# A change to a kernel

A Trainium2 kernel in raw Bass. Each change is traced through the code before it is run; then its result is given, and at the end why.

## The inputs

From the reference program:

~~~python
D_MODEL = 1024
BATCH = 1
SEQ = 512
DEPTH = 1
MEM_TOKENS = 256
N_MEM_HEADS = 4
DH_MEM = 128
MEM_WIDTH = N_MEM_HEADS * DH_MEM
N_DIFF_HEADS = 8
DH_DIFF = 64
DIFF_Q_WIDTH = N_DIFF_HEADS * 2 * DH_DIFF
DIFF_V_WIDTH = N_DIFF_HEADS * 2 * DH_DIFF
Q_BLOCK = 128
POOL_WINDOWS = (2, 4, 8, 16)
POOL_GROUPS = len(POOL_WINDOWS)
POOL_GROUP_WIDTH = 128
POOL_WIDTH = POOL_GROUPS * POOL_GROUP_WIDTH
N_BRANCHES = 3
IN_COLS = 2 * DIFF_Q_WIDTH + DIFF_V_WIDTH + POOL_WIDTH + MEM_WIDTH + N_BRANCHES * D_MODEL
D_FF = 2816
CONV_WIDTH = 3
NORM_EPS = 1e-6
DEPTH_2 = 2
GRID_W = 64
CTX_LEN = 256
HEAD_DIM = 64
ROPE_THETA = 10000.0
EPS = 1e-6
NEG_INF = -1e30
ATTN_SCALE = HEAD_DIM ** -0.5
A_HEADS = 8
A_KV_HEADS = 2
B_HEADS = 8
B_KV_HEADS = 2
B_WINDOW = 128
C_WIDTH = 512
C_CONV = 31
D_HEADS = 8
NA_KH = 8
NA_KW = 16
A_Q = A_HEADS * HEAD_DIM
A_KV = A_KV_HEADS * HEAD_DIM
B_Q = B_HEADS * HEAD_DIM
B_KV = B_KV_HEADS * HEAD_DIM
D_W = D_HEADS * HEAD_DIM
EVEN_IN = sum(EVEN_WIDTHS)
def setup_inputs(seed=0):
    out = dict(first_inputs(seed))
    for name, value in second_inputs(seed + 1).items():
        if name != "x":
            out[name + "_2"] = value
    return out
def setup_inputs(seed=0):
    import zlib
    import numpy as np
    out = dict(_drawn_inputs(seed))
    spreads = {}
    factors = {'lambda_k1': 3.181,
     'lambda_q2': 3.335,
     'norm_mem': 8.0,
     'conv_b': 3.311,
     'ctx_2': 5.928,
     'mod_b_2': 8.0,
     'norm_g_2': 8.0,
     'a_q_gain_2': 8.0,
     'a_k_gain_2': 8.0,
     'b_sink_2': 8.0,
     'c_dw_b_2': 42.828,
     'c_ln_g_2': 22.424,
     'c_ln_b_2': 57.481,
     'd_rpb_2': 8.0}
    for name, (base, spread) in spreads.items():
        noise = np.random.default_rng([zlib.crc32(name.encode()), seed]).standard_normal(out[name].shape)
        drawn = base * np.exp(spread * noise) if base else spread * noise
        out[name] = __import__('jax').numpy.asarray(drawn.astype(out[name].dtype))
    for name, factor in factors.items():
        out[name] = (out[name] * factor).astype(out[name].dtype)
    return out
~~~

## The kernel

This version passes the check below. Parts that the changes do not touch are left out, as marked.

~~~python
# ... lines 1 to 3 stand in the diff
import concourse.bass as bass
from concourse import mybir
from concourse.alu_op_type import AluOpType as ALU
F32 = mybir.dt.float32
F32R = mybir.dt.float32r
ACT = mybir.ActivationFunctionType
AX = mybir.AxisListType.X
P = 128
EPS = 1e-6
D_MODEL, SEQ, MEM, CTX = 1024, 512, 256, 256
DT = D_MODEL // P
NB = SEQ // P
CB = CTX // P
ALL = CTX + SEQ
# ... lines 18 to 23 left out
HEAD = 64
# ... lines 25 to 29 left out
MOD_COLS = 256
# ... lines 31 to 36 left out
    at, places = 0, {}
# ... lines 38 to 52 left out
def shape_tables():
# ... lines 54 to 76 left out
    q_col, k_col, _, used = near_columns()
# ... lines 78 to 91 left out
        self.at = {e: n + 1 for n, e in enumerate(self.events)}
# ... lines 93 to 96 left out
    def by(self, *event):
        event = event if len(event) > 1 else event[0]
        assert self.n < len(self.events) and self.events[self.n] == event, (self.name, event, self.events[self.n:self.n + 2])
        self.n += 1
        return self.sem, 1
ONE = lambda n: [1] * n
GATED_POOL = [1, 1, 2] * 4
JOBS = [("up_", ONE(4)), ("q", ONE(8)), ("k", ONE(8)), ("v", [0, 4] * 4), ("pg", GATED_POOL), ("qm", ONE(4)), ("km", ONE(4)),
# ... lines 105 to 109 left out
BY_ACT = dict(up_="-A-A", q="A" * 8, k="A" * 8, v="A" * 16, pg="AA--" * 4, qm="-A-A", km="-A-A", vm="-A-A", agt="AA--" * 4,
              mg="AA--" * 4, wo="A" * 8, dn="A" * 8, qA="AAAA", qB="AAAA", u0="--AA", u1="--AA", dq="AAAA", dk="AAAA",
              dv="A" * 12)
BY_DVE = dict(up_="D-D-", qm="D-D-", km="D-D-", vm="D-D-", qB="DDDD", wo2="D" * 8, u0="DD--", u1="DD--", cg="DDDD", wo3="D" * 8)
NORMS = ("h", "mem", "mix", "h2", "ffn", "hx0", "hx1", "c1", "final")
MOD_CHUNKS = 3 * D_MODEL // MOD_COLS
# ... lines 116 to 120 left out
def build(nc, a):
    PE, ACTE, DVE, POOL, SP = nc.tensor, nc.scalar, nc.vector, nc.gpsimd, nc.sync
# ... lines 123 to 125 left out
        at = base[0]
# ... lines 127 to 131 left out
    xT = sb("x_T", [P, DT, SEQ])
    hhi, hlo = sb("h_hi", [P, DT, SEQ], F32R), sb("h_lo", [P, DT, SEQ], F32R)
# ... lines 134 to 138 left out
    ones = sb("ones", [P, P])
# ... lines 140 to 145 left out
    modT = sb("mod_T", [P, 2, 24, 2])
# ... lines 147 to 160 left out
    def bank(b, n=512, off=0, parts=P):
        return ps[0:parts, b * 512 + off:b * 512 + off + n]
# ... lines 163 to 194 left out
    ahi, alo = put("a_hi", [P, DT, SEQ], F32R), put("a_lo", [P, DT, SEQ], F32R)
# ... lines 196 to 236 left out
    cT = nc.alloc_sbuf_tensor_at("ctx_T", [P, DT, CTX], F32, offset=R0)
# ... lines 238 to 307 left out
    for n, at in WORK_AT.items():
# ... lines 309 to 313 left out
    acc, asq = {}, {}
    for n, at in SUM_AT.items():
        put = region(at)
        acc[n] = put(f"sum_{n}", [P, SEQ])
        asq[n] = [put(f"sum_square_{n}{i}", [P, SEQ]) for i in range(2)]
# ... lines 319 to 327 left out
    first_chunk, n_chunks, chunk_last, round_after, n_tiles = {}, 0, [], {}, {}
    for job, ends in JOBS:
        first_chunk[job], u = n_chunks, 0
# ... lines 331 to 362 left out
    chunk_hi = signal("chunk_hi", range(n_chunks))
    chunk_lo = signal("chunk_lo", range(n_chunks))
    tile_done = signal("tile_done", [e for job, _ in JOBS for e in each(job, n_tiles[job])])
    freed_act = signal("freed_act", taken(BY_ACT))
    freed_dve = signal("freed_dve", taken(BY_DVE))
# ... lines 368 to 383 left out
    squared = signal("squared", [e for n in ("h2", "hx0", "layer", "c1", "final") for e in each(n, DT)])
    summed = signal("summed", [(n, t) for n in ("mix", "down", "layer", "c1", "final")
                               for t in range(n == "c1", DT - (n != "c1"))])
    last_square = signal("last_square", ("mix", "down"))
    h2_summed = signal("h2_summed", range(1, DT))
    cleared = signal("cleared", ["mix", "down", "layer", "final"])
    sqsum = signal("sqsum", [(n, t) for n in NORMS[2:] for t in (range(DT) if n == "hx0" else (DT - 1,))])
# ... lines 391 to 398 left out
    n_hi = signal("n_hi", [e for n in ("h", "mem") + applied for e in each(n, DT)])
    n_lo = signal("n_lo", [e for n in ("h", "mem") + applied for e in each(n, DT)])
    c_scaled = signal("c_scaled", range(DT))
# ... lines 402 to 407 left out
    qa_ctx_taken = signal("qa_ctx_taken", range(4))
    again_ctx_landed = nc.alloc_semaphore("ctx_again_landed")
    x_added = signal("x_added", each("mix", DT) + each("ffn", DT))
# ... lines 411 to 448 left out
    mod_set = signal("mod_set", mods)
# ... lines 450 to 542 left out
    def ring_bank(name, u):
        return BANK[name, u]
    def wait_bank(name, u):
        if BEFORE[name, u]:
            for s in EMPTIED[BEFORE[name, u]]:
                PE.wait_ge(*s)
# ... lines 549 to 562 left out
        return CTX if name in ("mem", "c0", "c1") else SEQ
# ... lines 564 to 567 left out
    FF = D_FF
    SOURCES = dict(
# ... lines 570 to 578 left out
        up=[c for i in range(FF // 256) for h in (0, FF) for c in at_cols(a["w_up"][0], h + 256 * i, h + 256 * i + 256)],
        dn=[c for t in range(8) for k in range(3)
            for c in at_cols(a["w_down"][0], P * t, P * t + P, P, 8 * k * P, min(8 * k + 8, FT) * P)],
        qA=at_cols(ev, 0, 512), qB=at_cols(ev, 1280, 1792), kA=at_cols(ev, 512, 640), vA=at_cols(ev, 640, 768), kB=at_cols(ev, 1792, 1920), vB=at_cols(ev, 1920, 2048),
        ag=at_cols(ev, 768, 1280), bg=at_cols(ev, 2048, 2560), wo2=at_cols(a["ev_w_out_2"][0], 0, 1024),
        u0=at_cols(od, 0, 256) + at_cols(od, 512, 768), u1=at_cols(od, 256, 512) + at_cols(od, 768, 1024),
        dq=at_cols(od, 1536, 2048), dk=at_cols(od, 2048, 2560), dv=at_cols(od, 2560, 3072), dg=at_cols(od, 3072, 3584),
        cg=at_cols(od, 1024, 1536), wo3=at_cols(a["od_w_out_2"][0], 0, 1024))
    CHUNKS = [c for job, _ in JOBS for c in SOURCES[job]]
# ... lines 588 to 644 left out
    def pool_squares():
        total = wdiag["h2"][:]
        for t in range(1, DT):
            POOL.wait_ge(*squared("h2", t))
            if t >= 2:
                POOL.wait_ge(*h2_summed(t - 1))
            POOL.tensor_tensor(total, total, wsq["h2"][t % 2][:], ALU.add).then_inc(*h2_summed.by(t))
# ... lines 652 to 654 left out
    def gpsimd_program():
        means = pool_windows()
        for c in range(n_chunks):
# ... lines 658 to 663 left out
            POOL.tensor_tensor(wlo[:, p, 0:n], raw[:, p, 0:n], f(whi[:, p, 0:n]), ALU.subtract).then_inc(*chunk_lo.by(c))
# ... lines 665 to 672 left out
            for at, heads_ in (("dq", (0, 1)), ("dk", (2, 3)), ("dg", (4, 5))):
                if c == first_chunk[at] + 2:
                    for head in heads_:
                        pool_bias(head)
            if 0 <= c - first_chunk["dg"] - 3 < 4:
                pool_gate_odd(c - first_chunk["dg"] - 3)
            if c == first_chunk["dg"] + 3:
                for head in (6, 7):
                    pool_bias(head)
    def chunk_views(c):
        _, kt, n = CHUNKS[c]
        return [t[:, c % PLACES, 0:kt * n].rearrange("p (k n) -> p k n", k=kt) for t in (whi, wlo)]
    def pair_views(c):
        assert c % 2 == 0
        return [t[:, c % PLACES:c % PLACES + 2, :].rearrange("p s (k n) -> p k s n", k=DT) for t in (whi, wlo)]
    def mm3(out, whi_, wlo_, xhi_, xlo_, first, last, flip=False):
        for n, (w, x) in enumerate(((wlo_, xhi_), (whi_, xlo_), (whi_, xhi_))):
# ... lines 690 to 695 stand in the diff
    def pe_tile(job, u, xs, hi, lo, kt, ready=None, order=None):
        b = ring_bank(job, u)
        wait_bank(job, u)
        for n, (xh, xl, tok_) in enumerate(xs):
            for i, k in enumerate(order or range(kt)):
                if ready:
                    ready(n, k)
                ins = mm3(bank(b + (1 if job == "vB" else 4) * n, tok_), hi[:, k], lo[:, k], xh[:, k, 0:tok_], xl[:, k, 0:tok_],
# ... lines 704 to 708 left out
        ins.then_inc(*tile_done.by(job, u))
        yield
    def pe_gemm(job, xs, ready=None, after_tile=None, first=0, order=None, tiles=None):
        for u in range(first, tiles or len(SOURCES[job])):
            c = first_chunk[job] + u
            PE.wait_ge(*chunk_lo(c))
            hi, lo = chunk_views(c)
            for _ in pe_tile(job, u, xs, hi, lo, DT, ready if u == 0 else None, order):
                yield
            if after_tile:
                after_tile(u)
    def pe_gated_branch(job, bx, kt, before_branch, ready):
        for j in range(4):
            c = first_chunk[job] + len(SOURCES[job]) // 4 * j
            for i in range(2):
                PE.wait_ge(*chunk_lo(c + i))
                hi, lo = chunk_views(c + i)
# ... lines 726 to 729 left out
            for i in range(2):
                n = c + 2 + (i if kt == DT else 0)
                PE.wait_ge(*chunk_lo(n))
                hi, lo = [w[:, :, (i * P if kt < DT else 0):(i * P if kt < DT else 0) + P] for w in chunk_views(n)]
                for _ in pe_tile(job, 4 * j + 2 + i, bx, hi, lo, kt, ready if j == i == 0 else None):
                    yield
    def pe_gemm_tokens(job, lhs, after_pair=None):
        for p in range(len(SOURCES[job]) // 2):
            c = first_chunk[job] + 2 * p
            PE.wait_ge(*chunk_lo(c + 1))
            hi, lo = pair_views(c)
# ... lines 741 to 751 left out
    def act_take(job, evict, long=lambda u: False):
# ... lines 753 to 759 left out
    def dve_take(job, evict, long=lambda u: False):
# ... lines 761 to 778 left out
    def act_copy(job, u, dst, src, scale=1.0):
        ACTE.wait_ge(*tile_done(job, u))
        ACTE.activation(dst, src, ACT.Copy, scale=scale).then_inc(*freed_act.by(job, u))
    def dve_copy(job, u, dst, src, scale=None):
# ... lines 783 to 787 left out
    def run(steps):
        for _ in steps:
            pass
    X = [(hhi, hlo, SEQ)]
# ... lines 792 to 798 left out
        dst, n, at, scale = T_COPIED[job]
# ... lines 800 to 804 left out
        dst, n, at, scale = T_COPIED[job]
# ... lines 806 to 809 left out
    def act_tokens(job, dst, every=False):
# ... lines 811 to 823 left out
    def pe_ctx_back(t):
        b, at = ctx_back_bank(t)
        for k in range(CB):
            ins = PE.transpose(bank(b, P, at + k * P), cin2[:, k, t * P:(t + 1) * P], ident[:])
        ins.then_inc(*fm_turned.by("c", t))
    def act_ctx_back(t):
        b, at = ctx_back_bank(t)
        ACTE.wait_ge(*fm_turned("c", t // 2 * 2 + 1))
        ACTE.activation(cT[:, t, :], bank(b, CTX, at), ACT.Copy).then_inc(*fm_act.by("c", t))
# ... lines 833 to 839 left out
    def act_token_to_split(name, hi, n, gain=None):
# ... lines 841 to 847 left out
    def dve_token_to_split(name, hi, lo, n, gain=None):
# ... lines 849 to 886 left out
    def pe_sum_of_sum(name, sum_, last):
        PE.wait_ge(*last)
        nb = tokens(name) // P
        for b in range(nb):
            ins = PE.matmul(bank(sum_bank(name), 1, b), sum_[:, b * P:(b + 1) * P], ones[:, 0:1], start=b == 0, stop=True,
                            skip_group_check=True)
        ins.then_inc(*sqsum.by(name, DT - 1))
    def pe_sum_and_last(name, of, waits):
        for n, (rows, wait) in enumerate(zip((acc[of], asq[of][(DT - 1) % 2]), waits)):
            PE.wait_ge(*wait)
            for b in range(NB):
                ins = PE.matmul(bank(7, 1, b), rows[:, b * P:(b + 1) * P], ones[:, 0:1], start=n == b == 0, stop=n == 1,
                                skip_group_check=True)
        ins.then_inc(*sqsum.by(name, DT - 1))
# ... lines 901 to 913 left out
    def pe_spread(name, b):
        PE.wait_ge(*rstd(name))
        nb = tokens(name) // P
        for k in range(nb):
            ins = PE.matmul(bank(b, P, k * P), statistics(name)[1][:, k:k + 1].to_broadcast([P, P]), ident[:])
        ins.then_inc(*spread.by(name))
# ... lines 920 to 925 left out
    def act_apply(name, hi, shift_of=None, beside=lambda t: None):
        n = tokens(name)
        to, of = orders(name)
        for t in range(DT):
            beside(t)
            ACTE.wait_ge(*n_scaled(name, t))
            if shift_of is None:
                ACTE.activation(hi[:, t, 0:n], wtmp[name][t % 3][:], ACT.Copy).then_inc(*n_hi.by(name, t))
            else:
                ACTE.activation(to(hi[:, t, 0:n]), of(wtmp[name][t % 3][:]), ACT.Identity,
                                bias=shift_of(t)).then_inc(*n_hi.by(name, t))
    def dve_apply(name, src, hi, lo, b, gain_of, shift_of=None):
        n = tokens(name)
        to, of = orders(name)
        def low(t):
            DVE.wait_ge(*n_hi(name, t))
            h = f(hi[:, t, 0:n])
            if shift_of is None:
                DVE.tensor_tensor(lo[:, t, 0:n], wtmp[name][t % 3][:], h, ALU.subtract).then_inc(*n_lo.by(name, t))
            else:
                DVE.scalar_tensor_tensor(to(lo[:, t, 0:n]), of(wtmp[name][t % 3][:]), shift_of(t), to(h), ALU.add,
                                         ALU.subtract).then_inc(*n_lo.by(name, t))
        DVE.wait_ge(*spread(name))
        for t in range(DT):
            if t >= 3:
                DVE.wait_ge(*n_lo(name, t - 3))
            DVE.scalar_tensor_tensor(wtmp[name][t % 3][:], src[:, t, :], gain_of(t), bank(b, n), ALU.mult,
                                     ALU.mult).then_inc(*n_scaled.by(name, t))
            if t:
                low(t - 1)
        low(DT - 1)
# ... lines 957 to 1030 left out
    def act_rms_of_rows(name, src, b, landed):
        rms_, _ = statistics(name)
# ... lines 1033 to 1120 left out
        for _ in range(4):
# ... lines 1122 to 1139 left out
        for _ in range(4):
# ... lines 1141 to 1150 left out
        for _ in range(4):
# ... lines 1152 to 1163 left out
    def pe_attention(x_, us, probs, probsT, before=lambda s: None):
        n = len(us)
        for s in range(n + 4):
# ... lines 1167 to 1177 left out
            if s < n:
# ... lines 1179 to 1182 left out
                for off, w, q_, k_ in u["scores"]:
                    ins = PE.matmul(ps[:, b * 512 + off:b * 512 + off + w], q_, k_, start=True, stop="added" not in u,
                                    skip_group_check="added" in u)
                for off, w, q_, k_ in u.get("added", ()):
                    ins = PE.matmul(ps[:, b * 512 + off:b * 512 + off + w], q_, k_, start=False, stop=True,
                                    skip_group_check=True)
# ... lines 1189 to 1205 left out
    def dve_attention(x_, us, probsT, scale=1.0, before=lambda s: None):
        n = len(us)
        for s in range(n + 4):
# ... lines 1209 to 1238 left out
            if 0 <= s - 2 < n:
                t, u = s - 2, us[s - 2]
                half = (u["n"] // P + 1) // 2 * P
                _, total, inv, esink = unit_stats(t)
# ... lines 1243 to 1254 left out
    def act_attention(x_, us, probs, probsT, scale=1.0, before=lambda s: None):
        n = len(us)
        for s in range(n + 4):
            if s < n:
                before(s)
            if 0 <= s - 1 < n:
                t, u, b = s - 1, us[s - 1], score_bank(x_, s - 1)
                neg_max, total, _, esink = unit_stats(t)
# ... lines 1263 to 1293 left out
        at, kinds = chained["dve"], mod_kinds(layer, m)
# ... lines 1295 to 1422 left out
    def act_gated_branch(job, after=lambda u: None, before_branch=lambda: None):
# ... lines 1424 to 1437 left out
    def dve_gated_branch(job, after=lambda u: None, before_branch=lambda: None):
# ... lines 1439 to 1538 left out
    def pe_branches():
        def before(s):
            if s == 0:
# ... lines 1542 to 1546 left out
                PE.wait_ge(*freed_dve("vm", 2))
        PE.wait_ge(*d_maxed(N_D - 1))
        PE.wait_ge(*d_copied(N_D - 1))
        at = pe_gated_branch("agt", [(ahi, alo, SEQ)], DT, lambda: pe_token_to_split(
            "ao", lambda t, k: qT[:, t, k * P:(k + 1) * P], DT, lambda t: head_scaled(t)),
            lambda n, k: PE.wait_ge(*ts_lo("ao", k)))
        for _ in range(5):
# ... lines 1554 to 1558 left out
    def act_branches():
# ... lines 1560 to 1562 left out
        at = act_gated_branch("agt", before_branch=lambda: act_token_to_split("ao", ahi, DT, subg))
        for _ in range(5):
            next(at)
        weave(at, act_attention("mem", mem_units, mprobs, mprobsT), 27, 20)
        def split(u):
            if u % 4 >= 2:
                t = u // 4 * 2 + u % 2
                if t == 0:
                    ACTE.wait_ge(*tile_done("agt", 15))
                ACTE.wait_ge(*mixed("mg", t))
                ACTE.activation(ahi[:, t, :], mixT[:, t, :], ACT.Copy, scale=0.5).then_inc(*mx_hi.by(t))
        run(act_gated_branch("mg", split, lambda: act_token_to_split("om", bhi, MEM_HEADS)))
    def dve_branches():
# ... lines 1576 to 1582 left out
        at = dve_gated_branch("agt", before_branch=lambda: dve_token_to_split("ao", ahi, alo, DT, subg))
        for _ in range(5):
            next(at)
        weave(at, dve_attention("mem", mem_units, mprobsT), 27, 20)
        def split(u):
            t = u // 4 * 2 + u % 2
            DVE.wait_ge(*mx_hi(t))
            DVE.scalar_tensor_tensor(alo[:, t, :], mixT[:, t, :], 0.5, f(ahi[:, t, :]), ALU.mult,
                                     ALU.subtract).then_inc(*mx_lo.by(t))
        run(dve_gated_branch("mg", split, lambda: dve_token_to_split("om", bhi, blo, MEM_HEADS)))
# ... lines 1593 to 1607 stand in the diff
            ins = PE.transpose(bank(ring_bank("x", t), P, k * P), xin2[:, k, t * P:(t + 1) * P], ident[:])
        ins.then_inc(*x_back.by(t))
    def act_mix():
        def evict(u):
            b = bank(ring_bank("wo", u))
            ACTE.wait_ge(*tile_done("wo", u))
            if u == DT - 1:
                ACTE.wait_ge(*summed("mix", u - 2))
                ACTE.activation(asq["mix"][u % 2][:], b, ACT.Square).then_inc(*last_square.by("mix"))
                ACTE.activation(yT[:, u, :], b, ACT.Copy).then_inc(*freed_act.by("wo", u))
                return
            ACTE.activation(yT[:, u, :], b, ACT.Copy)
            if u >= 2:
                ACTE.wait_ge(*summed("mix", u - 2))
            else:
                ACTE.wait_ge(*cleared("mix"))
            ACTE.activation(asq["mix"][u % 2][:], b, ACT.Square).then_inc(*freed_act.by("wo", u))
# ... lines 1625 to 1628 left out
        for t in range(DT):
            ACTE.wait_ge(*x_added("mix", t))
            ACTE.activation(hhi[:, t, :], xT[:, t, :], ACT.Identity, scale=col("norm_ffn_pre", t),
                            bias=zero1).then_inc(*n_hi.by("h2", t))
# ... lines 1633 to 1635 left out
            ACTE.activation(square[:], xT[:, t, :], ACT.Square).then_inc(*squared.by("h2", t))
# ... lines 1637 to 1640 left out
        ACTE.wait_ge(*spread("h2"))
        ACTE.activation(up_scale[:], bank(5), ACT.Copy).then_inc(*scale_set.by(0))
    def dve_mix():
        dve_clear("mix")
        for u in range(DT - 1):
            DVE.wait_ge(*freed_act("wo", u))
            dve_add_square("mix", u)
        dve_rstd("mix")
        DVE.wait_ge(*spread("mix"))
        for t in range(DT + 2):
            if t < DT:
                if t >= 2:
                    DVE.wait_ge(*x_added("mix", t - 2))
                dve_step(DVE.scalar_tensor_tensor(wtmp["mix"][t % 2][:], yT[:, t, :], col("norm_mix_post", t), bank(6),
                                                  ALU.mult, ALU.mult))
            if 1 <= t <= DT:
                DVE.wait_ge(dve_chain, chained["dve"] - (t < DT))
                DVE.wait_ge(*x_back(t - 1))
                DVE.tensor_tensor(xT[:, t - 1, :], bank(ring_bank("x", t - 1)), wtmp["mix"][(t - 1) % 2][:],
                                  ALU.add).then_inc(*x_added.by("mix", t - 1))
            if t >= 2:
                DVE.wait_ge(*n_hi("h2", t - 2))
                DVE.scalar_tensor_tensor(hlo[:, t - 2, :], xT[:, t - 2, :], col("norm_ffn_pre", t - 2),
                                         f(hhi[:, t - 2, :]), ALU.mult, ALU.subtract).then_inc(*n_lo.by("h2", t - 2))
        dve_rstd("h2")
        DVE.wait_ge(*scale_set(0))
    UP_FIRST = 3
    def pe_up_first():
        views = [chunk_views(first_chunk["up"] + u) for u in range(UP_FIRST)]
# ... lines 1670 to 1680 stand in the diff
    C_TURNS = {(20, 1): 0, (20, 3): 1, (20, 5): 2, (21, 1): 3, (21, 3): 4, (21, 5): 5, (22, 1): 6, (22, 3): 7}
    C_CHUNKS = {20: (0, 1, 2), 21: (3, 4, 5), 22: (6, 7)}
# ... lines 1683 to 1692 stand in the diff
            hi, lo = chunk_views(first_chunk["dn"] + c)
            if kk == 0:
                wait_bank("dn", u)
            for k in range(min(8, FT - 8 * kk)):
                kf = 8 * kk + k
                if u == 0:
                    PE.wait_ge(*ffn_lo(kf))
                ins = mm3(bank(ring_bank("dn", u)), hi[:, k, :], lo[:, k, :], fhi[:, kf, :], flo[:, kf, :], kf == 0,
                          kf == FT - 1)
                if (c, k) in C_TURNS:
                    pe_c_turn(C_TURNS[c, k])
# ... lines 1704 to 1717 stand in the diff
        else:
            PE.wait_ge(*c_scaled(t - 2))
        for k in range(CB):
            ins = PE.transpose(bank(6 + t % 2, P, k * P), cin[:, k, t * P:(t + 1) * P], ident[:])
        ins.then_inc(*c_turned.by(t))
    def pe_qa_ctx(u):
        c = first_chunk["qA"] + u
        PE.wait_ge(*chunk_lo(c))
        hi, lo = chunk_views(c)
        if u == 0:
            PE.wait_ge(*mod_set(1, MOD_LATE - 1))
        if u >= 2:
            PE.wait_ge(*qa_ctx_taken(u - 2))
        for k in range(DT):
            if u == 0:
                PE.wait_ge(*c_lo(k))
            ins = mm3(bank(4 + u % 2, CTX), hi[:, k, :], lo[:, k, :], chi[:, k, :], clo[:, k, :], k == 0, k == DT - 1)
            if k == DT - 1:
                ins.then_inc(*qa_ctx.by(u))
            yield
# ... lines 1738 to 1793 left out
    def act_c_rms():
        rms_, _ = statistics("c0")
# ... lines 1796 to 1825 left out
            DVE.wait_ge(*tile_done("up", n))
# ... lines 1827 to 1853 left out
        DVE.wait_ge(*tile_done("up", 43))
# ... lines 1855 to 1873 left out
    def shift(layer, cond_):
        return lambda t: modT[:, layer, t, cond_:cond_ + 1]
    def modulated_gain(layer, cond_):
        return lambda t: gsc[:, 2 * layer + cond_, t:t + 1]
# ... lines 1878 to 1882 left out
    def pe_rope(x_, n):
# ... lines 1884 to 1886 left out
        if x_ == "A":
            PE.wait_ge(*(freed_act("qA", n) if n < 4 else qk_ready("keys")))
            PE.wait_ge(*qk_ready("rotate"))
        turn = rotq if x_ == "A" and n < 4 else rotm
        PE.matmul(bank(ROPE_BANK[x_, n]), turn[:], ROPED[x_, n][:, CTX:]).then_inc(*rope_turned.by(x_, n))
    def dve_rope(x_, n):
# ... lines 1893 to 1905 left out
        DVE.tensor_tensor(s, s, w, ALU.add).then_inc(*roped.by(x_, n))
# ... lines 1907 to 1911 left out
    def act_keys_values(x_, u):
        job = "kv"[u] + x_
# ... lines 1914 to 1916 left out
        ACTE.wait_ge(*tile_done(job, 0))
        ACTE.activation(dst[:, CTX:], bank(b), ACT.Copy)
        ACTE.activation(dst[:, 0:CTX], bank(7 if job == "vB" else 4 + b, CTX), ACT.Copy).then_inc(*kv_taken.by(x_, u))
        act_round(first_chunk[job] + 3)
    def act_values(x_, b):
        ACTE.wait_ge(*v_turned(x_))
        for n in range(2):
            first, last = 4 * n, min(4 * n + 4, ALL // P)
# ... lines 1925 to 1955 stand in the diff
            if k == DT - 1:
                ins.then_inc(*tile_done.by("qA", u))
        for k in range(DT // 2):
# ... lines 1959 to 1964 stand in the diff
                pe_ctx_back(2 * u + 4)
                pe_ctx_back(2 * u + 5)
            for k in range(DT // 2, DT):
                PE.wait_ge(*n_lo("hx0", k))
# ... lines 1969 to 1982 left out
        def rope(n):
            PE.wait_ge(*(freed_act("qB", n) if n < 4 else kv_taken("B", 0)))
# ... lines 1985 to 1987 left out
        at = pe_gemm("vA", XC)
# ... lines 1989 to 1992 left out
        at = pe_gemm("kB", XC)
# ... lines 1994 to 1999 left out
        at = pe_gemm("qB", XC)
# ... lines 2001 to 2015 left out
        at = pe_gemm("vB", XC)
# ... lines 2017 to 2022 left out
        return pairs_
    def act_even_projections():
        def take_ctx(u):
            ACTE.wait_ge(*qa_ctx(u))
# ... lines 2027 to 2039 stand in the diff
                act_ctx_back(2 * u + 5)
            ACTE.wait_ge(*tile_done("qA", u))
            ACTE.activation(qT3["A"][:, u, CTX:], bank(ring_bank("qA", u)), ACT.Copy).then_inc(*freed_act.by("qA", u))
        run(act_take("qA", evict_a))
        ACTE.dma_start(band[:], a["t_band"]).then_inc(band_landed, 16)
        ACTE.wait_ge(*freed_act("qA", 3))
        for n in range(4):
            act_step(ACTE.activation(sq_tile[n][:], A_tiles[n], ACT.Square))
            act_after()
            ACTE.activation(A_tiles[n][:, 0:CTX], A_tiles[n][:, 0:CTX], ACT.Identity, scale=qgain,
# ... lines 2050 to 2053 left out
        ACTE.activation(qinv, bank(6, 48), ACT.Sqrt, bias=eps, scale=1.0).then_inc(*qk_rms.by("queries"))
# ... lines 2055 to 2062 left out
        at = act_take("qB", lambda u: act_copy("qB", u, qT3["B"][:, u, CTX:], bank(ring_bank("qB", u)), HEAD ** -0.5))
# ... lines 2064 to 2072 left out
    def dve_gains(layer):
        DVE.wait_ge(*mod_set(layer, (MOD_CHUNKS, MOD_LATE)[layer] - 1))
        for cn in range(2):
            g0 = places["norm_g_2"] + layer * DT
            ins = DVE.scalar_tensor_tensor(gsc[:, 2 * layer + cn, :], modT[:, layer, DT:2 * DT, cn], 1.0,
                                           cols[:, g0:g0 + DT], ALU.add, ALU.mult)
        ins.then_inc(*gains_set.by(layer))
    def dve_even_projections():
# ... lines 2081 to 2087 stand in the diff
        DVE.wait_ge(*qk_rms("queries"))
        dve_step(DVE.reciprocal(qinv, qinv))
        dve_after()
        DVE.tensor_scalar(qinv, qinv, -1.0, None, ALU.mult).then_inc(*qk_ready.by("queries"))
        DVE.wait_ge(*qk_rms("keys"))
# ... lines 2093 to 2096 left out
        at = dve_take("qB", lambda u: dve_copy("qB", u, qT3["B"][:, u, 0:CTX], bank(4 + ring_bank("qB", u), CTX),
# ... lines 2098 to 2107 left out
        at = 48 + 8 * (p % 4)
        return [small[:, at + j:at + j + 2] for j in (0, 2, 4, 6)]
    def turned_to(probsT, p, s, u, half):
        first, off = min(u["tiles"]), p % 2 * P + half * HEAD
# ... lines 2112 to 2118 left out
    def pe_scores(x_, p, u):
        for off, w, at in u["scores"]:
            for s in range(2):
                first = u["at"][s] + off
# ... lines 2123 to 2128 left out
    def pe_turn(x_, p, u, s, probs, last):
# ... lines 2130 to 2133 left out
        first = min(u["tiles"])
# ... lines 2135 to 2140 left out
    def pe_values(x_, g, us, probsT):
        u0, u1 = us[2 * g], us[2 * g + 1]
        first, second = set(u0["tiles"]), set(u1["tiles"])
# ... lines 2144 to 2148 left out
        for n, k in enumerate(tiles):
            lo, hi = 0 if k in first else P, 2 * P if k in second else P
# ... lines 2151 to 2157 left out
    def pe_pairs(x_, us, probs, probsT, before=lambda p: None, beside=lambda p: None):
# ... lines 2159 to 2174 left out
    def act_pairs(x_, us, probs, probsT, before=lambda p: None, beside=lambda p: None):
# ... lines 2176 to 2182 left out
        for p in range(n + 4):
# ... lines 2184 to 2188 left out
            if p < n:
                u = us[p]
                neg_max, total, _, esink = pair_stats(p)
# ... lines 2192 to 2207 left out
        at, n = u["at"][s], u["n"]
# ... lines 2209 to 2216 left out
    def dve_pairs(x_, us, probs, probsT, before=lambda p: None, beside=lambda p: None):
# ... lines 2218 to 2224 left out
        for p in range(n + 4):
# ... lines 2226 to 2232 left out
            if 1 <= p <= n:
                copy(p - 1, 0)
                u = us[p - 1]
                _, total, inv, esink = pair_stats(p - 1)
# ... lines 2237 to 2251 left out
        at = 48 + 16 * (g % 2)
# ... lines 2253 to 2315 left out
    def pe_even_gates():
        for i, (job, u) in enumerate(GATED):
            c = first_chunk[job] + u
            PE.wait_ge(*chunk_lo(c))
            hi, lo = chunk_views(c)
# ... lines 2321 to 2341 left out
        S = silu_t[i % 2]
# ... lines 2343 to 2390 left out
    def act_residual(job, name):
        def evict(u):
            ACTE.wait_ge(*(last_x("added") if (job, u) == ("wo2", DT - 1) else freed_dve(job, u)))
            if u == 0:
                ACTE.wait_ge(*cleared(name))
            if u >= 2:
                ACTE.wait_ge(*summed(name, u - 2))
            ACTE.activation(asq[name][u % 2][:], xT[:, u, :], ACT.Square).then_inc(*squared.by(name, u))
            if name == "final":
                ACTE.activation(xT[:, u, :], xT[:, u, :], ACT.Identity, scale=col("final_g_2", u),
                                bias=zero1).then_inc(*f_scaled.by(u))
        return act_take(job, evict)
    def dve_residual(job, name, layer, ctx):
        def evict(u):
            b = ring_bank(job, u)
            halves = (job, u) == ("wo2", DT - 1)
            DVE.wait_ge(*(last_x("product") if halves else tile_done(job, u)))
            new = bank(b), xT[:, u, :]
            if job == "wo3":
                new = strips(new[0]), grid(new[1])
# ... lines 2411 to 2417 stand in the diff
            ins.then_inc(*freed_dve.by(job, u))
            if u < DT - 1:
                DVE.wait_ge(*squared(name, u))
                dve_add_square(name, u)
# ... lines 2422 to 2435 left out
    def pe_even_out():
        first = first_chunk["wo2"]
        views = [chunk_views(first + u) for u in range(WO2_FIRST)]
        for k in range(DT):
            PE.wait_ge(*g_lo(*GATED[k]))
            for u, (hi, lo) in enumerate(views):
                b = ring_bank("wo2", u)
                if k == 0:
                    PE.wait_ge(*chunk_lo(first + u))
                    wait_bank("wo2", u)
                    if b + 4 == 6:
                        PE.wait_ge(*g_silu("bg", 3))
                mm3(bank(b), hi[:, k], lo[:, k], ghi[:, k, CTX:], glo[:, k, CTX:], k == 0, k == DT - 1)
                ins = mm3(bank(b + 4, CTX), hi[:, k], lo[:, k], ghi[:, k, 0:CTX], glo[:, k, 0:CTX], k == 0, k == DT - 1)
                if k == DT - 1:
                    ins.then_inc(*tile_done.by("wo2", u))
        late_product(WO2_FIRST - 1)
        run(pe_gemm("wo2", [(Tail(ghi, CTX), Tail(glo, CTX), SEQ), (Tail(ghi, 0), Tail(glo, 0), CTX)],
                    after_tile=late_product, first=WO2_FIRST, tiles=DT - 1))
        c, b = first + DT - 1, ring_bank("wo2", DT - 1)
        PE.wait_ge(*chunk_lo(c))
        hi, lo = chunk_views(c)
        wait_bank("wo2", DT - 1)
        for k in range(DT):
            ins = mm3(bank(b), hi[:, k], lo[:, k], ghi[:, k, CTX:], glo[:, k, CTX:], k == 0, k == DT - 1)
        ins.then_inc(*last_x.by("product"))
# ... lines 2462 to 2468 stand in the diff
            act_gated_high(i)
        act_round(first_chunk["wo2"] + 3)
        ACTE.preload_act_table(ACT.Sqrt)
        run(act_residual("wo2", "layer"))
    def dve_even_out():
# ... lines 2474 to 2477 left out
        done = dve_residual("wo2", "layer", 0, True)
        for u in range(DT):
# ... lines 2480 to 2482 left out
                        dve_mod_set(1, MOD_LATE + m - 1)
                    dve_weigh(1, MOD_LATE + m)
            if u == DT - 1:
                dve_mod_set(1, MOD_CHUNKS - 1)
# ... lines 2487 to 2508 stand in the diff
            hi, lo = views[u]
# ... lines 2510 to 2516 stand in the diff
        for u in range(U0_FIRST):
            for k in range(5, DT):
                PE.wait_ge(*n_lo("hx1", k))
                u0_step(u, k)
        run(pe_gemm("u0", X, first=U0_FIRST))
        pe_sum_of_sum("c1", wdiag["c1"], summed("c1", DT - 1))
        u1 = pe_gemm("u1", X)
        next(u1)
        next(u1)
        pe_spread("c1", 5)
        run(u1)
        run(pe_gemm("dq", X))
        run(pe_gemm("dk", XC, ready=lambda n, k: PE.wait_ge(*n_lo(("hx1", "c1")[n], k))))
        at = pe_gemm_tokens("dv", TOKENS["dv"])
        for _ in range(10):
# ... lines 2532 to 2546 left out
    def act_glu(i):
        job = f"u{i}"
        def evict(u):
            if u < 2:
                return
            ACTE.wait_ge(*tile_done(job, u))
            if i:
                ACTE.wait_ge(*glu_done(u - 2))
            ACTE.activation(utmp[u - 2][:], bank(ring_bank(job, u)), ACT.Tanh, scale=0.5).then_inc(*freed_act.by(job, u))
        return act_take(job, evict)
    def dve_glu(i):
        job = f"u{i}"
        def evict(u):
# ... lines 2560 to 2564 left out
            DVE.wait_ge(*freed_act(job, u))
            DVE.wait_ge(*freed_dve(job, u - 2))
# ... lines 2567 to 2571 left out
    def act_odd_projections():
# ... lines 2573 to 2575 left out
        ACTE.wait_ge(*product(1, MOD_CHUNKS - 1))
# ... lines 2577 to 2587 left out
        def evict_dq(u):
            ACTE.wait_ge(*tile_done("dq", u))
            for queries, at in outer_last(dqT[:, u, :]):
                ins = ACTE.activation(queries, bank(ring_bank("dq", u))[:, at], ACT.Copy, scale=HEAD ** -0.5)
            ins.then_inc(*freed_act.by("dq", u))
        run(act_take("dq", evict_dq))
        def evict_dk(u):
            b = ring_bank("dk", u)
            ACTE.wait_ge(*tile_done("dk", u))
            ACTE.activation(dkT[:, u, CTX:], bank(b), ACT.Copy)
            ACTE.activation(dkT[:, u, 0:CTX], bank(4 + b, CTX), ACT.Copy).then_inc(*freed_act.by("dk", u))
        run(act_take("dk", evict_dk))
# ... lines 2600 to 2606 stand in the diff
        run(dve_glu(0))
        dve_rstd("c1")
        dve_apply("c1", cT, chi, clo, 5, modulated_gain(1, 1), shift(1, 1))
        taps = dve_convolution()
        for _ in dve_glu(1):
            for _ in range(5):
                next(taps)
        run(taps)
    def dve_convolution():
        at = {}
        for pair in ((0, 1), (2, 3)):
            for n in range(CONV_TAPS):
                for t in pair:
# ... lines 2620 to 2631 left out
                    else:
                        DVE.scalar_tensor_tensor(yc[:, t, :], src, wcol, so_far_, ALU.mult, ALU.add).then_inc(*convolved.by(t))
                    yield
    def odd_pair(n, i):
# ... lines 2636 to 2638 left out
        at = [(0, 256, 0), (256, 256, CTX + i * P)] if inner else [(0, P, CTX), (P, P, CTX + 3 * P), (256, 256, 0)]
        first = 2 * P if inner else 0
# ... lines 2641 to 2692 left out
    def pe_odd_gates():
        for u in range(4):
            c = first_chunk["dg"] + u
            PE.wait_ge(*chunk_lo(c))
            hi, lo = chunk_views(c)
# ... lines 2698 to 2768 left out
        for queries, at in outer_last(dqT[:, u, :]):
# ... lines 2770 to 2773 left out
        for queries, at in outer_last(dqT[:, u, :]):
# ... lines 2775 to 2778 left out
        for queries, at in outer_last(dqT[:, u, :]):
# ... lines 2780 to 2858 left out
    def sync_program():
# ... lines 2860 to 2864 left out
        for c in range(PLACES, n_chunks):
            sp_chunk(c)
            if c == first_chunk["qB"]:
                SP.wait_ge(*tile_done("dn", 23))
# ... lines 2869 to 2873 left out
            if c == first_chunk["wo"] + 4:
                SP.wait_ge(*tile_done("mg", 15))
                SP.dma_start(xin2[:], a["x"][0].rearrange("(b p) d -> p b d", p=P)).then_inc(again_landed, 16)
        sp_end()
    def tensor_program():
        pe_first_projections()
# ... lines 2880 to 2887 stand in the diff
        pe_end()
    def scalar_program():
        act_start()
        act_first_projections()
# ... lines 2892 to 2946 left out
~~~

## The check

Each version is built for the chip and then run in the instruction-level simulator with its race detector on. The run must end, and the outputs must be finite and agree with the reference within bounds. A version can fail by a data race, a semaphore race, a deadlock, NaN or inf, wrong values, a read of memory that it has not written, or a refusal by the build. The simulator fills memory that was never written with NaN and refuses most reads of bytes that still belong to an earlier tile.

## Change 1, to the kernel above

~~~diff
--- before.py
+++ after.py
@@ -1,3 +1,4 @@
+import itertools
 import math
 from contextlib import contextmanager
 import numpy as np
@@ -690,6 +691,14 @@
             l, r = (x, w) if flip else (w, x)
             ins = PE.matmul(out, l, r, start=first and n == 0, stop=last and n == 2)
         return ins
+    def pe_high_first(job, views, name):
+        PE.wait_ge(*n_hi(name, 0))
+        for u, (hi, lo) in enumerate(views):
+            PE.matmul(bank(ring_bank(job, u)), lo[:, 0], hhi[:, 0, :], start=True, stop=False)
+            PE.matmul(bank(ring_bank(job, u)), hi[:, 0], hhi[:, 0, :], start=False, stop=False)
+        PE.wait_ge(*n_lo(name, 0))
+        for u, (hi, lo) in enumerate(views):
+            PE.matmul(bank(ring_bank(job, u)), hi[:, 0], hlo[:, 0, :], start=False, stop=False)
     def pe_idle(n, operand, b):
         for _ in range(n):
             PE.matmul(bank(b), operand[:, 0:P], operand[:, 0:SEQ])
@@ -1593,15 +1602,12 @@
     def pe_mix():
         run(pe_gemm("wo", [(ahi, alo, SEQ)], ready=lambda n, k: PE.wait_ge(*mx_lo(k))))
         PE.wait_ge(again_landed, 16)
+        pe_sum_and_last("mix", "mix", (summed("mix", DT - 2), last_square("mix")))
         pe_x_back(0)
+        pe_spread("mix", 6)
         pe_x_back(1)
-        PE.wait_ge(*freed_act("wo", 4))
-        pe_idle(3, ahi[:, 0, :], 0)
-        pe_sum_and_last("mix", "mix", (summed("mix", DT - 2), last_square("mix")))
-        pe_idle(7, ahi[:, 0, :], 0)
-        pe_spread("mix", 6)
         pe_x_back(2)
-        pe_idle(10, ahi[:, 0, :], 0)
+        pe_idle(6, ahi[:, 0, :], 0)
     def pe_x_back(t):
         wait_bank("x", t)
         for k in range(NB):
@@ -1670,11 +1676,14 @@
         for k in range(DT):
             if k + 3 < DT:
                 pe_x_back(k + 3)
+            if k == 0:
+                for u in range(UP_FIRST):
+                    PE.wait_ge(*chunk_lo(first_chunk["up"] + u))
+                    wait_bank("up", u)
+                pe_high_first("up", views, "h2")
+                continue
             PE.wait_ge(*n_lo("h2", k))
             for u, (hi, lo) in enumerate(views):
-                if k == 0:
-                    PE.wait_ge(*chunk_lo(first_chunk["up"] + u))
-                    wait_bank("up", u)
                 ins = mm3(bank(ring_bank("up", u)), hi[:, k], lo[:, k], hhi[:, k, :], hlo[:, k, :], k == 0, k == DT - 1)
                 if k == DT - 1:
                     ins.then_inc(*tile_done.by("up", u))
@@ -1683,10 +1692,16 @@
     def pe_ffn():
         pe_up_first()
         pe_sum_of_sum("h2", wdiag["h2"], h2_summed(DT - 1))
-        up = pe_gemm("up", X, first=UP_FIRST)
-        next(up)
-        pe_spread("h2", 5)
-        run(up)
+        c, b = first_chunk["up"] + UP_FIRST, ring_bank("up", UP_FIRST)
+        PE.wait_ge(*chunk_lo(c))
+        wait_bank("up", UP_FIRST)
+        hi, lo = chunk_views(c)
+        for k in range(DT):
+            ins = mm3(bank(b), hi[:, k], lo[:, k], hhi[:, k, :], hlo[:, k, :], k == 0, k == DT - 1)
+            if k == 0:
+                pe_spread("h2", 5)
+        ins.then_inc(*tile_done.by("up", UP_FIRST))
+        run(pe_gemm("up", X, first=UP_FIRST + 1))
         for c in range(24):
             u, kk = divmod(c, 3)
             PE.wait_ge(*chunk_lo(first_chunk["dn"] + c))
@@ -1704,14 +1719,13 @@
             ins.then_inc(*tile_done.by("dn", c))
             if c % 2 and 3 <= c < 3 + 2 * MOD_LATE:
                 pe_product(1, (c - 3) // 2)
-        run(pe_qa_ctx(0))
+        PE.wait_ge(*c_scaled(DT - 1))
         pe_sum_and_last("ffn", "down", (summed("down", DT - 2), last_square("down")))
-        at = pe_qa_ctx(1)
-        for _ in range(DT // 2):
-            next(at)
+        ctx_queries = itertools.chain(*[pe_qa_ctx(u) for u in range(4)])
+        next(ctx_queries)
+        next(ctx_queries)
         pe_spread("ffn", 6)
-        run(at)
-        run(pe_qa_ctx(2))
+        return ctx_queries
     def pe_c_turn(t):
         if t < 2:
             PE.wait_ge(*rows_normed(CB - 1))
@@ -1925,31 +1939,25 @@
             ins = ACTE.activation(v3[x_][:, first:last, :], bank(b + n, (last - first) * P).rearrange("p (k n) -> p k n", n=P),
                                   ACT.Copy)
         ins.then_inc(*v_taken.by(x_))
-    def pe_even_projections():
-        at = pe_qa_ctx(3)
+    def pe_even_projections(ctx_queries):
         views = [chunk_views(first_chunk["qA"] + u) for u in range(4)]
+        def queries_of_ctx(n):
+            for _ in range(n):
+                next(ctx_queries)
         for t in range(DT):
+            queries_of_ctx(1 if t else 6)
             PE.wait_ge(*squared("hx0", t))
             for b in range(NB):
                 ins = PE.matmul(bank(7, 1, b), wsq["hx0"][t % 2][:, b * P:(b + 1) * P], ones[:, 0:1],
                                 start=t == 0 and b == 0, stop=t == DT - 1, skip_group_check=True)
             ins.then_inc(*sqsum.by("hx0", t))
-            if t < 4:
-                next(at)
-                next(at)
+        queries_of_ctx(2)
+        pe_spread("hx0", 6)
+        queries_of_ctx(7)
         PE.wait_ge(again_ctx_landed, 16)
-        PE.wait_ge(*x_added("ffn", DT - 1))
-        pe_ctx_back(0)
-        pe_ctx_back(1)
-        PE.wait_ge(*qa_ctx_taken(2))
-        pe_ctx_back(2)
-        pe_ctx_back(3)
         for u in range(4):
+            PE.wait_ge(*chunk_lo(first_chunk["qA"] + u))
             wait_bank("qA", u)
-        pe_idle(8, views[3][0].rearrange("p k n -> p (k n)"), 0)
-        PE.wait_ge(*qa_ctx_taken(3))
-        pe_spread("hx0", 5)
-        pe_idle(6, views[3][0].rearrange("p k n -> p (k n)"), 0)
         def qa_step(u, k):
             hi, lo = views[u]
             ins = mm3(bank(ring_bank("qA", u)), hi[:, k, :], lo[:, k, :], hhi[:, k, :], hlo[:, k, :], k == 0, k == DT - 1)
@@ -1959,6 +1967,14 @@
             PE.wait_ge(*n_lo("hx0", k))
             for u in range(4):
                 qa_step(u, k)
+            if k < 2:
+                queries_of_ctx(4)
+        PE.wait_ge(*n_hi("hx0", DT - 1))
+        pe_ctx_back(0)
+        pe_ctx_back(1)
+        PE.wait_ge(*qa_ctx_taken(2))
+        pe_ctx_back(2)
+        pe_ctx_back(3)
         for u in range(4):
             if u < 2:
                 PE.wait_ge(*fm_act("c", 2 * u + 1))
@@ -2027,13 +2043,15 @@
             ACTE.activation(qT3["A"][:, u, 0:CTX], bank(4 + u % 2, CTX), ACT.Copy).then_inc(*qa_ctx_taken.by(u))
         def ready(t):
             ACTE.wait_ge(*x_added("ffn", t))
-            if t in (3, 6):
-                take_ctx(t // 3 + 1)
-        take_ctx(0)
-        take_ctx(1)
+            if t == 3:
+                take_ctx(0)
         act_squares("hx0", xT, ready)
         act_rms("hx0", False)
-        act_apply("hx0", hhi, shift(0, 0), lambda t: act_ctx_back(t - 4) if t >= 4 else None)
+        take_ctx(1)
+        act_apply("hx0", hhi, shift(0, 0), lambda t: take_ctx(2) if t == 3 else None)
+        take_ctx(3)
+        for t in range(4):
+            act_ctx_back(t)
         def evict_a(u):
             if u < 2:
                 act_ctx_back(2 * u + 4)
@@ -2081,7 +2099,7 @@
         dve_gains(1)
         dve_rstd("hx0")
         DVE.wait_ge(*gains_set(1))
-        dve_apply("hx0", xT, hhi, hlo, 5, modulated_gain(0, 0), shift(0, 0))
+        dve_apply("hx0", xT, hhi, hlo, 6, modulated_gain(0, 0), shift(0, 0))
         DVE.wait_ge(rope_landed, 5 * 16)
         DVE.tensor_scalar(rotq[:], rotm[:], qgain, None, ALU.mult).then_inc(*qk_ready.by("rotate"))
         dve_rope("A", 0)
@@ -2411,7 +2429,7 @@
             ins = DVE.scalar_tensor_tensor(new[1], new[0], modT[:, layer, 16 + u, 0:1], new[1], ALU.mult, ALU.add)
             if halves:
                 ins.then_inc(*last_x.by("added"))
-                DVE.wait_ge(*tile_done(job, u))
+                return
             if ctx:
                 ins = DVE.scalar_tensor_tensor(cT[:, u, :], bank(4 + b, CTX), modT[:, layer, 16 + u, 1:2], cT[:, u, :],
                                                ALU.mult, ALU.add)
@@ -2462,7 +2480,20 @@
         late_product(DT - 1)
         for k in range(DT):
             ins = mm3(bank(b + 4, CTX), hi[:, k], lo[:, k], ghi[:, k, 0:CTX], glo[:, k, 0:CTX], k == 0, k == DT - 1)
+            if k == 4:
+                pe_layer_sums()
         ins.then_inc(*tile_done.by("wo2", DT - 1))
+    def pe_layer_sums():
+        PE.wait_ge(*mod_set(1, MOD_CHUNKS - 2))
+        PE.wait_ge(*summed("layer", DT - 2))
+        for b in range(NB):
+            PE.matmul(bank(7, 1, b), acc["layer"][:, b * P:(b + 1) * P], ones[:, 0:1], start=b == 0, stop=False,
+                      skip_group_check=True)
+        PE.wait_ge(*squared("layer", DT - 1))
+        for b in range(NB):
+            ins = PE.matmul(bank(7, 1, b), asq["layer"][(DT - 1) % 2][:, b * P:(b + 1) * P], ones[:, 0:1], start=False,
+                            stop=True, skip_group_check=True)
+        ins.then_inc(*sqsum.by("hx1", DT - 1))
     def act_even_out():
         ACTE.wait_ge(*p_attended("E", 23))
         for i in range(EARLY, len(GATED)):
@@ -2487,22 +2518,11 @@
             next(done)
     U0_FIRST = 3
     def pe_odd_projections():
-        PE.wait_ge(*mod_set(1, MOD_CHUNKS - 2))
-        PE.wait_ge(*summed("layer", DT - 2))
-        for b in range(NB):
-            PE.matmul(bank(7, 1, b), acc["layer"][:, b * P:(b + 1) * P], ones[:, 0:1], start=b == 0, stop=False,
-                      skip_group_check=True)
-        PE.wait_ge(*squared("layer", DT - 1))
-        for b in range(NB):
-            ins = PE.matmul(bank(7, 1, b), asq["layer"][(DT - 1) % 2][:, b * P:(b + 1) * P], ones[:, 0:1], start=False,
-                            stop=True, skip_group_check=True)
-        ins.then_inc(*sqsum.by("hx1", DT - 1))
         views = [chunk_views(first_chunk["u0"] + u) for u in range(U0_FIRST)]
         for u in range(U0_FIRST):
             PE.wait_ge(*chunk_lo(first_chunk["u0"] + u))
             wait_bank("u0", u)
-        pe_idle(10, views[0][0].rearrange("p k n -> p (k n)"), 0)
-        pe_spread("hx1", 5)
+        pe_spread("hx1", 4)
         PE.wait_ge(*mod_set(1, MOD_CHUNKS - 1))
         pe_idle(6, views[0][0].rearrange("p k n -> p (k n)"), 0)
         def u0_step(u, k):
@@ -2510,7 +2530,8 @@
             ins = mm3(bank(ring_bank("u0", u)), hi[:, k], lo[:, k], hhi[:, k, :], hlo[:, k, :], k == 0, k == DT - 1)
             if k == DT - 1:
                 ins.then_inc(*tile_done.by("u0", u))
-        for k in range(5):
+        pe_high_first("u0", views, "hx1")
+        for k in range(1, 5):
             PE.wait_ge(*n_lo("hx1", k))
             for u in range(U0_FIRST):
                 u0_step(u, k)
@@ -2600,7 +2621,11 @@
         run(act_tokens("dv", dvt, True))
     def dve_odd_projections():
         dve_rstd("hx1")
-        dve_apply("hx1", xT, hhi, hlo, 5, modulated_gain(1, 0), shift(1, 0))
+        u = DT - 1
+        DVE.wait_ge(*tile_done("wo2", u))
+        DVE.scalar_tensor_tensor(cT[:, u, :], bank(4 + ring_bank("wo2", u), CTX), modT[:, 0, 16 + u, 1:2], cT[:, u, :],
+                                 ALU.mult, ALU.add).then_inc(*freed_dve.by("wo2", u))
+        dve_apply("hx1", xT, hhi, hlo, 4, modulated_gain(1, 0), shift(1, 0))
         dve_squares_summed("c1")
         DVE.memset(uT[:, :, 0:PADC], 0.0)
         dve_step(DVE.memset(uT[:, :, PADC + SEQ:], 0.0))
@@ -2880,8 +2905,7 @@
         pe_diff_stage()
         pe_branches()
         pe_mix()
-        pe_ffn()
-        run(pe_even_projections())
+        run(pe_even_projections(pe_ffn()))
         pe_even_out()
         run(pe_odd_projections())
         pe_odd_out()
~~~

### Trace

1. Hunks in order.
 - `itertools` import.
 - New `pe_high_first`: three products of k=0, split so that the two using `hhi` run before `n_lo`; banks of `job`.
 - `pe_mix`: the sum (bank 7) and the spread (bank 6) move earlier; the wait `freed_act("wo", 4)` and idle matmuls go.
 - `pe_up_first`: k=0 goes through `pe_high_first`.
 - `pe_ffn`: "up" tile 3 is written out, with the h2 spread after k=0. At the end there is a wait on `c_scaled(7)`, and the four `pe_qa_ctx` are chained and returned.
 - `pe_even_projections`: pulls the chain; spread moves from bank 5 to 6; `pe_ctx_back(0..3)` move later.
 - ACT `take_ctx` and `act_ctx_back` reordered; DVE apply of hx0 reads bank 6.
 - `dve_residual` returns early for wo2 tile 7; its `cT` update moves into `dve_odd_projections`.
 - `pe_layer_sums` runs inside wo2 tile 7's ctx loop; hx1 spread and apply use bank 4; u0 k=0 uses `pe_high_first`.

2. `pe_high_first`: is any product lost or doubled? `mm3` does lo·xhi, hi·xlo, hi·xhi. The new code does lo·`hhi` with `start=True`, hi·`hhi`, then hi·`hlo`, all into `bank(ring_bank(job, u))`. Three products, one start. The following k=1 call has `first` false, and the stop comes at k=7. The three open groups were already interleaved by the old loop, one per ring bank, so no start clears another group's bits. `hhi[:, 0, :]` is written by ACT with `n_hi.by(name, t)`, waited for first; `hlo` is covered by `n_lo(name, 0)`.

3. `pe_up_first` at k=0: `pe_x_back(3)` is issued, then chunk waits and `wait_bank("up", u)`, then the products. Could `wait_bank` now block the DVE? The DVE needs only `x_back` and `n_hi("h2", ..)` for its first steps, and x_back 0 to 3 are already issued, as before. `continue` skips only an increment tied to k==DT-1, so `tile_done` keeps its count. u0 starts its remaining loop at k=1: consistent.

4. `pe_mix`: removed wait `freed_act("wo", 4)`. Who covers the later `pe_idle(6, ..., 0)`? `pe_sum_and_last` waits `summed("mix", 6)`, and the DVE does that add only after `freed_act("wo", 6)`, a higher value of the same counter. Covered. The spread waits `rstd("mix")`, which needs only the sum already issued; the DVE's first `x_back` need comes after the spread, and x_back(0) is ahead of it anyway. No cycle.

5. `pe_ffn`, tile 3: `wait_bank`, `chunk_lo`, eight `mm3`, one `tile_done.by("up", 3)`, then `first=4`. The spread into bank 5 sits inside the group of tile 3, as it did after `next(up)`. Events stay in order.

6. `pe_ffn`, end: the old `pe_qa_ctx(0)` came before bank 7 was summed into; its waits were `chunk_lo(c)`, `c_lo(k)` and `mod_set(1, MOD_LATE - 1)`. Banks 6 and 7 hold the c turns (`bank(6 + t % 2, ...)`), and `pe_c_turn` itself reuses them on `c_scaled(t - 2)`, so the new `c_scaled(DT - 1)` closes both. It is reachable: the old order needed c's split finished here too. Does a modulation product sit in bank 7? Its bank is in left-out lines; the c turns occupy 6 and 7 and `pe_qa_ctx` takes the `mod_set` wait just before writing bank 4, which it still does. No printed line shows a conflict.

7. Count of the chain: 4 × 8 = 32 yields. Pulled: 2 in `pe_ffn`, 6 at t=0, 7 for t=1..7, 2, 7, then 4+4. 2+6+7+2+7+8 = 32, so no `StopIteration` and `qa_ctx(3)` is incremented by item 31.

8. Waits of the chain against ACT.
 - Item 7 (`qa_ctx(0)`) is issued at t=0 before `squared("hx0", 0)`; ACT takes it at t=3.
 - Item 15 (`qa_ctx(1)`) and item 16, which waits `qa_ctx_taken(0)`, come after the t loop. ACT's `act_rms` needs only the t loop, and then `take_ctx(1)` needs item 15.
 - Items 17 to 23 finish `qa_ctx(2)` before any hx0 product; ACT takes it in front of apply t=3.
 - Item 24 waits `qa_ctx_taken(1)`, which ACT passes before apply t=0.
 - `take_ctx(3)` needs item 31, pulled at k=1, which needs `n_lo("hx0", 1)` only.
 
 Every edge points backwards; no deadlock.

9. Bank 6 for hx0: the ffn spread lay there, read by the DVE until its `x_added` steps. The new spread waits `rstd("hx0")`, later on that DVE queue. Then does `pe_ctx_back` overwrite bank 6 too early? The old wait on `x_added("ffn", 7)` suggests these turns use it. The new line `PE.wait_ge(*n_hi("hx0", DT - 1))` follows ACT's `n_scaled("hx0", 7)`, the DVE's last read of the spread. The second pair still waits `qa_ctx_taken(2)`. ACT copies 0 to 3 after `take_ctx(3)`, before tiles 4 to 7 in `evict_a`: `fm_act` keeps its order, and PE's `fm_act("c", 1)` wait is met.

10. `chi`/`clo` are read later now; they remain operands of the kA/vA products through `XC`, so nothing reuses them in between. `chunk_lo` for qA tiles is waited explicitly again.

11. wo2 tile 7: `pe_layer_sums` writes bank 7 with `start` between k=4 and k=5 of a group in `bank(b + 4, CTX)`. A start clears the bits of a whole bank, as the Trainium skill's PSUM page states, so is b+4 equal to 7? The earlier code wrote the same bank 7 after `squared("layer", 7)` alone, with no wait for the DVE's read of the ctx half; that would have raced, so b is not 3. `if b + 4 == 6` fits a ring of three, giving b=1 and bank 5 for tile 7. `BANK` itself is left out.

12. Its waits: `squared("layer", 7)` needs ACT after `last_x("added")`, from the DVE after `last_x("product")`, already issued. `mod_set(1, MOD_CHUNKS - 2)` comes ahead of the DVE's `MOD_CHUNKS - 1`, which follows `late_product(DT - 1)`, also issued. No cycle.

13. The moved `cT` update: the DVE waits `tile_done("wo2", 7)` after `dve_rstd("hx1")`. PE emits that without needing the spread. `freed_dve.by("wo2", 7)` still precedes u0's events. If `wait_bank("u0", ..)` needs it, it comes before `dve_apply`, so PE reaches the spread. The spread moves to bank 4, whose tile-6 half the DVE read earlier in its queue, before `rstd`. The c1 readers of `cT` follow the apply on the DVE; any ACT reader is in left-out lines.

14. Weighing: no failure is found. The riskiest accesses are bank 4 for hx1 and `pe_ctx_back` onto bank 6; the first rests on `rstd("hx1")` following the DVE's reads, the second is closed by `PE.wait_ge(*n_hi("hx0", DT - 1))`. Left-out bank maps leave some doubt. The forecast is a pass.

Verdict before the run: it passes the check (chance of passing: 77 in 100).

### Result

The version passed the check.

## Why change 1 passed

A near version failed with a data race:

~~~text
RaceCondition: Single-core race (core 0)
READ(w_lo_51) without proper synchronization with prior op WRITE(w_lo_51) which is Pool instruction #205, but this READ is only synchronized with Pool instructions through #204.
Prior Instruction I-1194 :  PL TensorTensor wait:S[chunk_hi]>=160 out=[dt.float32r@w_lo_51_set+3072:[[4096, 128], [1, 1024]]] in=[dt.float32@w_raw_49_set+3072:[[4096, 128], [1, 1024]], dt.float32@w_hi_50_set+3072:[[4096, 128], [1, 1024]]] op=AluOpType.subtract  update:S[chunk_lo]++1
[cut]
~~~

From that version to this one:

~~~diff
--- before.py
+++ after.py
@@ -1957,4 +1957,5 @@
         PE.wait_ge(again_ctx_landed, 16)
         for u in range(4):
+            PE.wait_ge(*chunk_lo(first_chunk["qA"] + u))
             wait_bank("qA", u)
         def qa_step(u, k):
~~~

The place most easily broken is `qa_step(3, 0)`, which reads the `whi`/`wlo` place of chunk `first_chunk["qA"] + 3`. PE used to meet that chunk's `chunk_lo` early: the passing kernel ran `next(at)` on `pe_qa_ctx(3)` at t=0, and its first lines wait `chunk_lo(c)`. In the change, `pe_qa_ctx(3)` is the last of the chain. Before the first `qa_step`, 2+6+7+2+7 = 24 items are pulled, all of tiles 0 to 2; item 24, which holds the wait for tile 3, comes only after `qa_step(u, 0)` for all four u. So the added `PE.wait_ge(*chunk_lo(first_chunk["qA"] + u))` is what orders the read.

The near version lacks only that line. Its message fits: the write covers w_lo at +3072, which is the fourth place of 1024 in rows of 4096, is Pool instruction #205 and increments `chunk_lo`, while the read is ordered only through #204. The printed part does not name the reader; `qa_step(3, 0)` is likely.

The rule, from the message and code: in this kernel a PE read of a chunk needs an earlier wait on `chunk_lo` for that chunk or a later one (`pe_gemm_tokens` waits only `chunk_lo(c + 1)` for its pair). The other reorderings raised no report in this pass.

On a chip. No chip run of this version is shown, and a pass in the simulator leaves that open.

The trace in hindsight. The forecast was right. The decisive line appears in step 10, "`chunk_lo` for qA tiles is waited explicitly again", but no step says why it is needed: tile 3's own wait sits in item 24, after the first `qa_step` round, so for tile 3 the line is the first such wait and not one made "again". Step 7's count of 32 and step 8's item positions recount correctly and would have shown it.

Step 1, "idle matmuls go": in `pe_mix` two calls went and the third stays as `pe_idle(6, ahi[:, 0, :], 0)`.

Step 11, "after `squared("layer", 7)` alone": the earlier code's first writes of bank 7, with the start, came before that wait, after `mod_set(1, MOD_CHUNKS - 2)` and `summed("layer", DT - 2)`. None of the three waits stands for the DVE's read of the ctx half, so the step's inference does not change.

Step 6's modulation product, step 10's `XC` and the ring of three in steps 11 and 13 rested on left-out lines; the pass shows no conflict there in the simulator.

To carry over. When a generator that held a chunk's first wait is pulled later, check for every other reader of that chunk on the same engine whether a wait on the signal for that chunk, or for a later one, still comes before it.
